# Buffers and completion semaphores for the final gather of expert result rows, and its pacing against the combining sums

A Trainium2 kernel in raw Bass, reviewed for correctness before it was run.

## The reference

~~~python
import math
import jax, jax.numpy as jnp
from jax import lax
import numpy as np
D_MODEL = 1024
BATCH = 1
SEQ = 512
DEPTH = 1
POOL_WIDTH = 512
POOL_WINDOWS = (2, 4, 8, 16)
POOL_GROUPS = 4
POOL_GROUP_DIM = POOL_WIDTH // POOL_GROUPS
SGU_WIDTH = 512
SGU_CHUNK = 128
SGU_HEADS = 4
SGU_HEAD_DIM = SGU_WIDTH // SGU_HEADS
SSM_WIDTH = 512
SSM_GROUP_DIM = 16
SSM_GROUPS = SSM_WIDTH // SSM_GROUP_DIM
SSM_STATE = 64
N_BRANCHES = 3
BRANCH_WIDTH = 512
IN_COLS = POOL_WIDTH + 2 * SGU_WIDTH + SSM_WIDTH + N_BRANCHES * D_MODEL
N_GROUPS = 4
EXPERTS_PER_GROUP = 8
N_EXPERTS = N_GROUPS * EXPERTS_PER_GROUP
EXPERT_TOP_K = 2
D_EXPERT = D_MODEL // 2
EPS = 1e-6
kernel_name = "hybrid_pool_sgu_s5_hmoe"
F32 = jnp.float32
def rmsnorm(x, g):
    xf = x.astype(F32)
    y = xf * lax.rsqrt(jnp.mean(xf * xf, axis=-1, keepdims=True) + EPS)
    return (y * g.astype(F32)).astype(x.dtype)
def layernorm(x, g, b):
    xf = x.astype(F32)
    mu = jnp.mean(xf, axis=-1, keepdims=True)
    var = jnp.mean(jnp.square(xf - mu), axis=-1, keepdims=True)
    y = (xf - mu) * lax.rsqrt(var + EPS)
    return (y * g.astype(F32) + b.astype(F32)).astype(x.dtype)
def pool_mixer(xa, pool_w, pool_scale):
    B_, L, _ = xa.shape
    xf = xa.astype(F32)
    maxw = POOL_WINDOWS[-1]
    cs = jnp.cumsum(xf, axis=1)
    cp = jnp.pad(cs, ((0, 0), (maxw + 1, 0), (0, 0)))
    pos = jnp.arange(L)
    outs = []
    for gi, w in enumerate(POOL_WINDOWS):
        ch = slice(gi * POOL_GROUP_DIM, (gi + 1) * POOL_GROUP_DIM)
        count = jnp.minimum(pos + 1, w).astype(F32)[:, None]
        win_sum = cp[:, maxw + 1:maxw + 1 + L, ch] - cp[:, maxw + 1 - w:maxw + 1 - w + L, ch]
        outs.append(win_sum / count - xf[..., ch])
    diff = jnp.stack(outs, axis=2)
    y = jnp.einsum('blgc,gcd->blgd', diff, pool_w.astype(F32)).reshape(B_, L, POOL_WIDTH)
    return (y * pool_scale.astype(F32)).astype(xa.dtype)
def sgu_mixer(xb, ln_g, ln_b, w_s, b_s):
    z = jax.nn.gelu(xb)
    u, v = jnp.split(z, 2, axis=-1)
    v = layernorm(v, ln_g, ln_b)
    B_, L, _ = v.shape
    n_chunks = L // SGU_CHUNK
    v = v.reshape(B_, n_chunks, SGU_CHUNK, SGU_HEADS, SGU_HEAD_DIM)
    mask = jnp.tril(jnp.ones((SGU_CHUNK, SGU_CHUNK), dtype=bool))[None]
    w = jnp.where(mask, w_s, jnp.zeros_like(w_s))
    s = jnp.einsum('hts,bnshc->bnthc', w, v) + b_s.T[None, None, :, :, None]
    return u * s.reshape(B_, L, SGU_WIDTH)
def _ssm_combine(e1, e2):
    a1, b1 = e1
    a2, b2 = e2
    return a1 * a2, a2 * b1 + b2
def s5_mixer(xc, a_re, a_im, log_dt, b_re, b_im, c_re, c_im, d_skip, glu_w, glu_b):
    B_, L, _ = xc.shape
    lam = lax.complex(a_re.astype(F32), a_im.astype(F32))
    dt = jnp.exp(log_dt.astype(F32))[:, None]
    lam_bar = jnp.exp(lam * dt)
    b = lax.complex(b_re.astype(F32), b_im.astype(F32))
    b_bar = ((lam_bar - 1.0) / lam)[..., None] * b
    c = lax.complex(c_re.astype(F32), c_im.astype(F32))
    u = xc.astype(F32).reshape(B_, L, SSM_GROUPS, SSM_GROUP_DIM)
    bu = jnp.einsum('blgc,gpc->blgp', u.astype(jnp.complex64), b_bar)
    a = jnp.broadcast_to(lam_bar, bu.shape)
    _, states = lax.associative_scan(_ssm_combine, (a, bu), axis=1)
    y = jnp.einsum('blgp,gcp->blgc', states, c).real
    y = y + d_skip.astype(F32).reshape(SSM_GROUPS, SSM_GROUP_DIM) * u
    y = jax.nn.gelu(y.reshape(B_, L, SSM_WIDTH))
    y = y * jax.nn.sigmoid(y @ glu_w.astype(F32) + glu_b.astype(F32))
    return y.astype(xc.dtype)
def hier_moe(h, rg_w, rg_b, re_w, re_b, w_gate, w_up, w_down):
    B_, L, D = h.shape
    t = h.reshape(-1, D)
    g_logits = (t @ rg_w + rg_b).astype(F32)
    g_probs = jax.nn.softmax(g_logits, axis=-1)
    g_val, g_idx = lax.top_k(g_probs, 1)
    e_logits = (t @ re_w + re_b).astype(F32).reshape(-1, N_GROUPS, EXPERTS_PER_GROUP)
    e_sel = jnp.take_along_axis(e_logits, g_idx[:, :, None], axis=1)[:, 0]
    e_val, e_idx = lax.top_k(e_sel, EXPERT_TOP_K)
    e_w = jax.nn.softmax(e_val, axis=-1) * g_val
    global_idx = g_idx * EXPERTS_PER_GROUP + e_idx
    combine = jnp.einsum('tk,tke->te', e_w,
                         jax.nn.one_hot(global_idx, N_EXPERTS, dtype=F32)).astype(h.dtype)
    out = jnp.zeros_like(t)
    for e in range(N_EXPERTS):
        y = (jax.nn.silu(t @ w_gate[e]) * (t @ w_up[e])) @ w_down[e]
        out = out + combine[:, e:e + 1] * y
    return out.reshape(B_, L, D)
def setup_inputs(seed: int = 0) -> dict:
    key = jax.random.key(seed)
    ks = jax.random.split(key, 32)
    nrm = jax.random.normal
    D = D_MODEL
    G, P, C = SSM_GROUPS, SSM_STATE, SSM_GROUP_DIM
    x = nrm(ks[0], (BATCH, SEQ, D), F32)
    norm_mix_g = 1.0 + 0.02 * nrm(ks[1], (DEPTH, D), F32)
    w_in = nrm(ks[2], (DEPTH, D, IN_COLS), F32) * D ** -0.5
    b_gate = 0.02 * nrm(ks[3], (DEPTH, N_BRANCHES * D), F32)
    pool_w = nrm(ks[4], (DEPTH, POOL_GROUPS, POOL_GROUP_DIM, POOL_GROUP_DIM), F32) * POOL_GROUP_DIM ** -0.5
    pool_scale = 1.0 + 0.02 * nrm(ks[5], (DEPTH, POOL_WIDTH), F32)
    sgu_ln_g = 1.0 + 0.02 * nrm(ks[6], (DEPTH, SGU_WIDTH), F32)
    sgu_ln_b = 0.02 * nrm(ks[7], (DEPTH, SGU_WIDTH), F32)
    sgu_w = 0.5 * nrm(ks[8], (DEPTH, SGU_HEADS, SGU_CHUNK, SGU_CHUNK), F32) * SGU_CHUNK ** -0.5
    sgu_b = 1.0 + 0.02 * nrm(ks[9], (DEPTH, SGU_HEADS, SGU_CHUNK), F32)
    ssm_a_re = -0.5 + 0.01 * nrm(ks[10], (DEPTH, G, P), F32)
    ssm_a_im = math.pi * jnp.arange(P, dtype=F32)[None, None, :] + 0.01 * nrm(ks[11], (DEPTH, G, P), F32)
    ssm_log_dt = jax.random.uniform(ks[12], (DEPTH, G), F32, math.log(1e-3), math.log(1e-1))
    ssm_b_re = nrm(ks[13], (DEPTH, G, P, C), F32) * (0.5 / C) ** 0.5
    ssm_b_im = nrm(ks[14], (DEPTH, G, P, C), F32) * (0.5 / C) ** 0.5
    ssm_c_re = nrm(ks[15], (DEPTH, G, C, P), F32) * (0.5 / P) ** 0.5
    ssm_c_im = nrm(ks[16], (DEPTH, G, C, P), F32) * (0.5 / P) ** 0.5
    ssm_d = nrm(ks[17], (DEPTH, SSM_WIDTH), F32)
    glu_w = nrm(ks[18], (DEPTH, SSM_WIDTH, SSM_WIDTH), F32) * SSM_WIDTH ** -0.5
    glu_b = 0.02 * nrm(ks[19], (DEPTH, SSM_WIDTH), F32)
    w_branch = nrm(ks[20], (DEPTH, N_BRANCHES, BRANCH_WIDTH, D), F32) * BRANCH_WIDTH ** -0.5
    w_out = nrm(ks[21], (DEPTH, D, D), F32) * D ** -0.5
    norm_ffn_g = 1.0 + 0.02 * nrm(ks[22], (DEPTH, D), F32)
    router_group_w = nrm(ks[23], (DEPTH, D, N_GROUPS), F32) * D ** -0.5
    router_group_b = 0.01 * nrm(ks[24], (DEPTH, N_GROUPS), F32)
    router_expert_w = nrm(ks[25], (DEPTH, D, N_EXPERTS), F32) * D ** -0.5
    router_expert_b = 0.01 * nrm(ks[26], (DEPTH, N_EXPERTS), F32)
    exp_w_gate = nrm(ks[27], (DEPTH, N_EXPERTS, D, D_EXPERT), F32) * D ** -0.5
    exp_w_up = nrm(ks[28], (DEPTH, N_EXPERTS, D, D_EXPERT), F32) * D ** -0.5
    exp_w_down = nrm(ks[29], (DEPTH, N_EXPERTS, D_EXPERT, D), F32) * D_EXPERT ** -0.5
    norm_final_g = 1.0 + 0.02 * nrm(ks[30], (D,), F32)
    return {"x": x, "norm_mix_g": norm_mix_g, "w_in": w_in, "b_gate": b_gate,
            "pool_w": pool_w, "pool_scale": pool_scale,
            "sgu_ln_g": sgu_ln_g, "sgu_ln_b": sgu_ln_b, "sgu_w": sgu_w, "sgu_b": sgu_b,
            "ssm_a_re": ssm_a_re, "ssm_a_im": ssm_a_im, "ssm_log_dt": ssm_log_dt,
            "ssm_b_re": ssm_b_re, "ssm_b_im": ssm_b_im, "ssm_c_re": ssm_c_re, "ssm_c_im": ssm_c_im,
            "ssm_d": ssm_d, "glu_w": glu_w, "glu_b": glu_b,
            "w_branch": w_branch, "w_out": w_out, "norm_ffn_g": norm_ffn_g,
            "router_group_w": router_group_w, "router_group_b": router_group_b,
            "router_expert_w": router_expert_w, "router_expert_b": router_expert_b,
            "exp_w_gate": exp_w_gate, "exp_w_up": exp_w_up, "exp_w_down": exp_w_down,
            "norm_final_g": norm_final_g}
def reference(x, norm_mix_g, w_in, b_gate, pool_w, pool_scale, sgu_ln_g, sgu_ln_b, sgu_w, sgu_b,
              ssm_a_re, ssm_a_im, ssm_log_dt, ssm_b_re, ssm_b_im, ssm_c_re, ssm_c_im, ssm_d,
              glu_w, glu_b, w_branch, w_out, norm_ffn_g, router_group_w, router_group_b,
              router_expert_w, router_expert_b, exp_w_gate, exp_w_up, exp_w_down, norm_final_g):
    B_, L, D = x.shape
    a_end = POOL_WIDTH
    b_end = a_end + 2 * SGU_WIDTH
    c_end = b_end + SSM_WIDTH
    for l in range(DEPTH):
        h = rmsnorm(x, norm_mix_g[l])
        proj = h @ w_in[l]
        ya = pool_mixer(proj[..., :a_end], pool_w[l], pool_scale[l])
        yb = sgu_mixer(proj[..., a_end:b_end], sgu_ln_g[l], sgu_ln_b[l], sgu_w[l], sgu_b[l])
        yc = s5_mixer(proj[..., b_end:c_end], ssm_a_re[l], ssm_a_im[l], ssm_log_dt[l],
                      ssm_b_re[l], ssm_b_im[l], ssm_c_re[l], ssm_c_im[l], ssm_d[l],
                      glu_w[l], glu_b[l])
        ys = jnp.stack([ya, yb, yc], axis=2)
        branches = jnp.einsum('blkc,kcd->blkd', ys, w_branch[l])
        gates = jax.nn.sigmoid(proj[..., c_end:].reshape(B_, L, N_BRANCHES, D)
                               + b_gate[l].reshape(N_BRANCHES, D))
        merged = jnp.sum(gates * branches, axis=2)
        x = x + merged @ w_out[l]
        h2 = rmsnorm(x, norm_ffn_g[l])
        x = x + hier_moe(h2, router_group_w[l], router_group_b[l], router_expert_w[l],
                         router_expert_b[l], exp_w_gate[l], exp_w_up[l], exp_w_down[l])
    return rmsnorm(x, norm_final_g)
_drawn_inputs = setup_inputs
def setup_inputs(seed=0):
    import zlib
    import numpy as np
    out = dict(_drawn_inputs(seed))
    spreads = {}
    factors = {'b_gate': 4.864,
     'pool_scale': 10.935,
     'sgu_ln_g': 42.133,
     'sgu_ln_b': 45.098,
     'sgu_b': 17.909,
     'ssm_a_re': 64.0,
     'ssm_a_im': 25.816,
     'ssm_log_dt': 22.056,
     'ssm_b_re': 28.352,
     'ssm_b_im': 34.88,
     'ssm_c_re': 29.752,
     'ssm_c_im': 46.248,
     'glu_b': 54.973,
     'router_group_b': 33.712,
     'router_expert_b': 18.471,
     'norm_final_g': 21.139,
     'norm_ffn_g': 4.989,
     'glu_w': 5.353}
    for name, (base, spread) in spreads.items():
        noise = np.random.default_rng([zlib.crc32(name.encode()), seed]).standard_normal(out[name].shape)
        drawn = base * np.exp(spread * noise) if base else spread * noise
        out[name] = __import__('jax').numpy.asarray(drawn.astype(out[name].dtype))
    for name, factor in factors.items():
        out[name] = (out[name] * factor).astype(out[name].dtype)
    return out
~~~

## The kernel before

This version passed the check below.

Parts that the change does not touch are left out, as marked.

~~~python
from contextlib import ExitStack
import math
import numpy as np
import concourse.bass as bass
from concourse import mybir
F32 = mybir.dt.float32
F32R = mybir.dt.float32r
I32 = mybir.dt.int32
U32 = mybir.dt.uint32
ALU = mybir.AluOpType
ACT = mybir.ActivationFunctionType
X = mybir.AxisListType.X
P = 128
T = 512
NT = T // P
D = 1024
KD = D // P
W = 512
MW = W // P
EPS = 1e-6
G = 32
Q = G // 2
S = 64
CH = 16
J = 8
NC = T // J
NE = 32
F = 512
KF = F // P
CAP = 64
NOV = 2 * T // CAP - 2
NB = 2 * NE + NOV
BIG = 3.0e38
MAGIC = 12582912.0
C_SSM, C_V, C_POOL, C_U = 1536, 1024, 0, 512
GATE_STEPS = [(half, k) for k in range(3) for half in range(2)]
WIN_COLS = [C_SSM, C_POOL, C_U, C_V] + [2048 + k * D + half * W for half, k in GATE_STEPS]
PRM = ["are", "aim", "ldt", "dt", "r", "th", "n", "n2", "t1", "t2", "t3", "thr", "nhalf", "s", "c", "cosm1",
# ... lines 39 to 67 left out
def trunk(nc, x, norm_mix_g, w_in, b_gate, pool_w, pool_scale, sgu_ln_g, sgu_ln_b, sgu_w, sgu_b,
# ... lines 69 to 72 left out
    xc_d = nc.dram_tensor("xc_scratch", (W, T), F32, kind="Internal").ap()
    y_d = nc.dram_tensor("y_scratch", (W, T), F32, kind="Internal").ap()
    h2_d = nc.dram_tensor("h2_scratch", (T, D), F32, kind="Internal").ap()
    tok_d = nc.dram_tensor("token_of_slot", (NB * CAP, 1), F32, kind="Internal").ap()
    res_d = nc.dram_tensor("result_rows", (NB * CAP, D), F32, kind="Internal").ap()
    with ExitStack() as ctx:
        ctx.enter_context(nc.allow_non_contiguous_dma(reason="small parameter vectors"))
        def sb(name, shape, dt=F32):
            return ctx.enter_context(nc.sbuf_tensor(name, shape, dt))
        def sem(name):
            return ctx.enter_context(nc.semaphore(name))
        ps = ctx.enter_context(nc.psum_tensor("ps", [P, 8, 512], F32))
        base = (nc.sbuf_base + 31) // 32 * 32
        ring = sb("ring", [P, 6, 4096])
        xb = sb("xb", [P, 4096])
        hb = sb("hb", [P, 4096])
# ... lines 89 to 91 left out
        vb = sb("vb", [P, 2048])
        mb = sb("mb", [P, 4096])
        late = sb("late", [P, 2048])
        lng = late[:, 0:W]
# ... lines 96 to 99 left out
        def overlaid(name, shape, floats):
            return nc.alloc_sbuf_tensor_at(name, shape, F32R, offset=base + 4 * floats)
        O_X, O_H, O_A, O_U, O_C = (4096 * 6 + d for d in (0, 4096, 8192, 10240, 12288))
        O_LATE = 4096 * 6 + 8192 + 4 * 2048 + 4096
        h_hi, h_lo = overlaid("h_hi", [P, KD, T], O_X), overlaid("h_lo", [P, KD, T], O_H)
        y_hi = overlaid("y_hi", [P, MW, T], O_LATE)
        y_lo = [overlaid(f"y_lo{k}", [P, MW, T], at) for k, at in enumerate((O_A, O_U, O_C))]
        SW = W // 2
        wg_hi, wg_lo, wb_hi, wb_lo = ([overlaid(f"{n}{s}", [P, k, SW], 4096 * 2 + 6144 * s + at) for s in range(2)]
                                      for n, k, at in (("wg_hi", KD, 0), ("wg_lo", KD, 2048), ("wb_hi", MW, 4096), ("wb_lo", MW, 5120)))
        prm = sb("prm", [P, len(PRM), Q])
        pw_re = sb("pw_re", [P, J + 1, Q])
# ... lines 112 to 124 left out
        idx_now = sb("idx_now", [CAP, 4], U32)
        row_u = sb("row_u", [P, 8], U32)
        wts = sb("wts", [P, 8])
        ovi = sb("ovi", [1, NOV + 1], I32)
        second = sb("second", [1, 2, NE], I32)
        BG, GB, PSC, DSK, GMX, GFF, GFX = 0, 24, 28, 32, 36, 44, 52
        x3 = xb[:].rearrange("p (i d) -> p i d", i=NT)
        toep = xb[:].rearrange("p (g n) -> p g n", g=G)
        hT = hb[:].rearrange("p (k t) -> p k t", k=KD)
        A = ab[:].rearrange("p (m t) -> p m t", m=MW)
        U = ub[:].rearrange("p (m t) -> p m t", m=MW)
        C = cb[:].rearrange("p (m t) -> p m t", m=MW)
        V = vb[:].rearrange("p (m t) -> p m t", m=MW)
        M = mb[:].rearrange("p (k t) -> p k t", k=KD)
        slot_k = [ring[:, s].rearrange("p (k n) -> p k n", k=KD) for s in range(6)]
        slot_h = [ring[:, s].rearrange("p (k n) -> p k n", k=KF) for s in range(6)]
        spare = ring[:, 2:5].rearrange("p s n -> p (s n)")
        NCP = Q * (J + 1) * CH
        cp_re = spare[:, 0:NCP].rearrange("p (q j c) -> p q j c", q=Q, j=J + 1)
# ... lines 144 to 150 left out
        ctmp = spare[:, o + 2048:o + 2048 + NCP]
        btT = [ring[:, 5, Q * P * r:Q * P * (r + 1)].rearrange("p (q n) -> p q n", q=Q) for r in range(2)]
        u8v = u8.rearrange("p (g c) -> p g c", g=G)
        y8v = y8.rearrange("p (g c) -> p g c", g=G)
# ... lines 155 to 160 left out
        PAD = 16
        win = [tmp6[:, (PAD + T) * i:(PAD + T) * (i + 1)] for i in range(2)]
        bt_pre = [mb[:, Q * P * r:Q * P * (r + 1)].rearrange("p (q j c) -> p q j c", q=Q, j=J) for r in range(2)]
        ker = mb[0:CH].rearrange("p (g n) -> p g n", g=G)
        gluw = mb[:, 2048:4096].rearrange("p (k n) -> p k n", k=MW)
        b_raw = [ub[:, 256 * r:256 * (r + 1)].rearrange("p (q c) -> p q c", q=Q) for r in range(2)]
        b_bar = [ub[:, 512 + 256 * r:768 + 256 * r].rearrange("p (q c) -> p q c", q=Q) for r in range(2)]
# ... lines 168 to 171 left out
        ldt_nat = vb[0:Q, 1024:1026]
        wb_slot = [ring[:, 5, 2048 * i:2048 * (i + 1)].rearrange("p (k n) -> p k n", k=MW) for i in range(2)]
        rw = vb[:, 0:KD * 36].rearrange("p (k n) -> p k n", k=KD)
        sig = [vb[:, 512 + 512 * i:1024 + 512 * i] for i in range(2)]
# ... lines 176 to 187 left out
        def table(*shape):
# ... lines 189 to 194 left out
            if len(shape) == 3:
                a = a.rearrange("p (a b c) -> p a b c", a=shape[0], b=shape[1])
            return a
        GE = NE // 4
        logits_zone = hb[:, 3072:3072 + NT * 36].rearrange("p (i n) -> p i n", i=NT)
        zones[1][1] += NT * 36
        R = {name: table(*shape) for name, shape in {
# ... lines 202 to 208 left out
        def c_(name):
            return prm[:, PRM.index(name)]
        x_in = [sem(f"x_in{i}") for i in range(NT)]
        params_in, consts_in, b_in = sem("params_in"), sem("consts_in"), sem("b_in")
        win_in = [sem(f"win_in{s}") for s in range(2)]
        wb_in = [sem(f"wb_in{s}") for s in range(2)]
        glu_in, router_in = sem("glu_in"), sem("router_in")
        x_again = sem("x_again")
        xc_stored, u8_in, y_stored, yT_in, ker_in = (sem(n) for n in ("xc_stored", "u8_in", "y_stored", "yT_in", "ker_in"))
        bank_full = [sem(f"bank_full{b}") for b in range(8)]
        bank_out = [sem(f"bank_out{b}") for b in range(8)]
        ident_ready, sgw_masked, ldt_spread, consts_made = (sem(n) for n in ("ident_ready", "sgw_masked", "ldt_spread", "consts_made"))
        gp_step, dve_step = sem("gp_step"), sem("dve_step")
        ssq_ready, std_ready, xn_ready = sem("ssq_ready"), sem("std_ready"), sem("xn_ready")
        dt_ready, angle_ready, act_prm = sem("dt_ready"), sem("angle_ready"), sem("act_prm")
        cp_ready, btpre_ready = sem("cp_ready"), sem("btpre_ready")
        var_ready, vstd_ready, vn_ready = sem("var_ready"), sem("vstd_ready"), sem("vn_ready")
        toep_zero, diff_ready, st_ready = sem("toep_zero"), sem("diff_ready"), sem("st_ready")
        ych_ready, yg_ready, yc_ready = sem("ych_ready"), sem("yg_ready"), sem("yc_ready")
        h_hi_ready, h_lo_ready, w_hi_ready, w_lo_ready, y_hi_ready, y_lo_ready = (
            sem(n) for n in ("h_hi_ready", "h_lo_ready", "w_hi_ready", "w_lo_ready", "y_hi_ready", "y_lo_ready"))
        merge_mul, merge_done, masks_ready = sem("merge_mul"), sem("merge_done"), sem("masks_ready")
        ssq2_ready, std2_ready, h2_ready = sem("ssq2_ready"), sem("std2_ready"), sem("h2_ready")
        h2_stored = [sem(f"h2_stored{i}") for i in range(2)]
        onehot_ready, exp_in, exp_out, exp2_in, exp2_out = (sem(n) for n in ("onehot_ready", "exp_in", "exp_out", "exp2_in", "exp2_out"))
        tok_zero, rows_ready, tok_scattered, tok_in = sem("tok_zero"), sem("rows_ready"), sem("tok_scattered"), sem("tok_in")
        out_stored, gfin_in, sums_ready, ssq3_ready, std3_ready, outrow_ready = (
            sem(n) for n in ("out_stored", "gfin_in", "sums_ready", "ssq3_ready", "std3_ready", "outrow_ready"))
        over_zero = sem("over_zero")
        fin_step = sem("fin_step")
        passed = sem("passed")
        picked = [sem(f"picked{i}") for i in range(2)]
        idx_ready, ov_ready, idx_copied, ov_idx_copied = (sem(n) for n in ("idx_ready", "ov_ready", "idx_copied", "ov_idx_copied"))
        KINDS = ("gate", "up", "down")
        def per_side(name):
            return [sem(f"{name}{b}") for b in range(2)]
        ew_in = [{k: sem(f"{k}_weights_in{b}") for k in KINDS} for b in range(2)]
        done = [{k: sem(f"{k}_done{b}") for k in KINDS} for b in range(2)]
        xg_in, xt_full, xgT_ready, silu_ready = per_side("xg_in"), per_side("xt_full"), per_side("xgT_ready"), per_side("silu_ready")
        act_ready, at_full, actT_ready = per_side("act_ready"), per_side("at_full"), per_side("actT_ready")
        res_ready, res_stored = per_side("res_ready"), per_side("res_stored")
        done2 = {k: sem(f"second_{k}_done") for k in KINDS}
        (xg2_in, xt2_full, xgT2_ready, silu2_ready, act2_ready, at2_full, actT2_ready, res2_ready, res2_stored,
         idx2_copied, results_stored) = (
            sem("second_" + n) for n in ("xg_in", "xt_full", "xgT_ready", "silu_ready", "act_ready", "at_full",
                                         "actT_ready", "res_ready", "res_stored", "idx_copied",
                                         "results_stored"))
        ov_w, ov_done = sem("ov_weights_in"), {k: sem(f"ov_{k}_done") for k in KINDS}
        (ov_xg_in, ov_xt_full, ov_xgT_ready, ov_silu_ready, ov_act_ready, ov_at_full, ov_actT_ready, ov_res_ready,
         ov_res_stored) = (sem("ov_" + n) for n in ("xg_in", "xt_full", "xgT_ready", "silu_ready", "act_ready",
                                                    "at_full", "actT_ready", "res_ready", "res_stored"))
        def full(eng, name):
            b, n = place[name]
            eng.wait_ge(bank_full[b], n)
            return ps[:, b]
        def taken(eng, name):
            b, n = place[name]
            eng.wait_ge(bank_out[b], n)
        def out_of(name):
            return bank_out[place[name][0]]
        block = ctx.enter_context(nc.Block())
        EW = ({"gate": 2, "up": 3, "down": 4}, {"gate": 5, "up": 0, "down": 1})
        TURNS = NE // 2
        w_src = {"gate": exp_w_gate[0].rearrange("e (p k) n -> e p (k n)", p=P),
                 "up": exp_w_up[0].rearrange("e (p k) n -> e p (k n)", p=P),
                 "down": exp_w_down[0].rearrange("e (k p) n -> e p k n", p=P)}
# ... lines 275 to 277 left out
        HALF = F // 2
        def weights(eng, b, kind, e, signal):
            src = w_src[kind][e] if isinstance(e, int) else w_src[kind][bass.ds(e, 1)]
            dst = ring[:, EW[b][kind]]
            if kind == "down":
                dst = slot_h[EW[b][kind]]
                if not isinstance(e, int):
                    src = src.rearrange("e p k n -> p (e k) n")
# ... lines 286 to 288 left out
        xg2, res2 = vb[0:CAP, 0:D], cb[:, 1536:2048]
        def turn_x(pe, rows):
            pe.sem_inc(passed, 1)
            v = rows.rearrange("t (p k) -> t k p", k=KD)
            for k in range(KD):
                t = nc.tensor.transpose(xt_bank[:, k], v[:, k], ident[0:CAP, 0:CAP])
            return t
        def hidden(b, kind, bank):
            w = slot_k[EW[b][kind]]
            for k in range(KD):
                for h in range(2):
                    t = nc.tensor.matmul(ps[CAP * h:CAP * (h + 1), bank, 0:HALF], xgT[b][:, k],
                                         w[:, k, HALF * h:HALF * (h + 1)], start=k == 0, stop=k == KD - 1)
            return t
        def turn_act(b):
            for j in range(2):
                t = nc.tensor.transpose(at_bank[:, j], act_[b][:, P * j:P * (j + 1)], ident[:])
            return t
        def down(b, bank):
            w = slot_h[EW[b]["down"]]
            for n, (h, j) in enumerate((h, j) for h in range(2) for j in range(2)):
                for c in range(2):
                    t = nc.tensor.matmul(ps[CAP * c:CAP * (c + 1), bank], actT[b][:, j, CAP * h:CAP * (h + 1)],
                                         w[:, 2 * h + j, W * c:W * (c + 1)], start=n == 0, stop=n == 3)
            return t
        def gain(b):
            return nc.vector.tensor_tensor(xgT[b], xt_bank, cols[:, GFX:GFX + KD].unsqueeze(2).to_broadcast((P, KD, CAP)), ALU.mult)
        def store_rows(eng, src, block, signal):
            for c in range(2):
                eng.dma_start(res_d[bass.ds(block * CAP, CAP), W * c:W * (c + 1)],
                              src[CAP * c:CAP * (c + 1)]).then_inc(signal, 16)
        def second_of(eng, e):
            at = [second[0:1, c, e:e + 1] if isinstance(e, int) else second[0:1, c, bass.ds(e, 1)] for c in range(2)]
            return eng.value_load(at[0], min_val=0, max_val=1), eng.value_load(at[1], min_val=0, max_val=NE)
        def each_over(eng, body):
            n = eng.value_load(ovi[0:1, NOV:NOV + 1], min_val=0, max_val=NOV)
            with eng.If(n > 0):
                body(0, True)
            with eng.Fori(1, NOV) as o_:
                with eng.If(n > o_):
                    body(o_, False)
            return n
        def experts_sync(sp):
            full(sp, ("br", 5, MW - 1))
            for kind in KINDS:
                weights(sp, 0, kind, 0, ew_in[0][kind])
            weights(sp, 1, "gate", 1, ew_in[1]["gate"])
            full(sp, ("o", NT - 1, 1))
            for kind in ("up", "down"):
# ... lines 338 to 356 left out
            def over(o_, first):
                e = sp.value_load(ovi[0:1, bass.ds(o_, 1)] if not first else ovi[0:1, 0:1], min_val=0, max_val=NE - 1)
                for kind in KINDS:
                    if not first:
# ... lines 361 to 363 left out
            for i in range(NT):
                sp.wait_ge(outrow_ready, i + 1)
                sp.dma_start(out[0, i * P:(i + 1) * P, :], x3[:, i]).then_inc(out_stored, 16)
            sp.wait_ge(out_stored, 16 * NT)
        def experts_tensor(pe):
# ... lines 369 to 375 left out
            def turn(i, first):
                for b in range(2):
                    for kind, bank in (("gate", B_GATE), ("up", B_UP)):
                        pe.wait_ge(ew_in[b][kind], i * 16 + 16)
                        if kind == "gate":
                            pe.wait_ge(xgT_ready[b], i + 1)
                        hidden(b, kind, bank).then_inc(done[b][kind], 1)
# ... lines 383 to 392 left out
                    with pe.If(flag > 0):
                        pe.wait_ge(xg2_in, before * 16 + 16)
                        turn_x(pe, xg2).then_inc(xt2_full, 1)
                        pe.wait_ge(xgT2_ready, before + 1)
                        hidden(b, "gate", B_GATE).then_inc(done2["gate"], 1)
                        hidden(b, "up", B_UP).then_inc(done2["up"], 1)
                        pe.wait_ge(act2_ready, before + 1)
# ... lines 400 to 407 left out
            def over(o_, first):
# ... lines 409 to 414 left out
                if first:
                    pe.wait_ge(res_ready[0], TURNS)
                hidden(0, "gate", B_GATE).then_inc(ov_done["gate"], 1)
                hidden(0, "up", B_UP).then_inc(ov_done["up"], 1)
                pe.wait_ge(ov_act_ready, o_ + 1)
# ... lines 420 to 425 left out
        def experts_vector(v):
            v.wait_ge(xt_full[0], 1)
            gain(0).then_inc(xgT_ready[0], 1)
            def turn(i, first):
                for b in range(2):
                    v.wait_ge(silu_ready[b], i + 1)
                    v.wait_ge(done[b]["up"], i + 1)
                    if not first:
                        v.wait_ge(at_full[b], i)
                    nc.vector.tensor_tensor(act_[b], silu[b], ps[:, B_UP, 0:HALF], ALU.mult).then_inc(act_ready[b], 1)
                    v.wait_ge(xt_full[1 - b], i + 1 + b)
                    if b == 1 or not first:
# ... lines 438 to 440 left out
                    if not first:
                        v.wait_ge(done[b]["down"], i)
                    nc.vector.tensor_copy(actT[b], at_bank).then_inc(actT_ready[b], 1)
                    flag, before = second_of(v, i * 2 + b)
                    with v.If(flag > 0):
                        v.wait_ge(xt2_full, before + 2)
                        gain(b).then_inc(xgT2_ready, 1)
                        v.wait_ge(silu2_ready, before + 1)
                        v.wait_ge(done2["up"], before + 1)
                        nc.vector.tensor_tensor(act_[b], silu[b], ps[:, B_UP, 0:HALF], ALU.mult).then_inc(act2_ready, 1)
                        v.wait_ge(at2_full, before + 1)
                        nc.vector.tensor_copy(actT[b], at_bank).then_inc(actT2_ready, 1)
            turn(0, True)
            with v.Fori(1, TURNS) as i:
                turn(i, False)
            def over(o_, first):
                v.wait_ge(ov_xt_full, o_ + 1)
                if first:
                    v.wait_ge(done[0]["up"], TURNS)
                gain(0).then_inc(ov_xgT_ready, 1)
                v.wait_ge(ov_silu_ready, o_ + 1)
                v.wait_ge(ov_done["up"], o_ + 1)
                nc.vector.tensor_tensor(act_[0], silu[0], ps[:, B_UP, 0:HALF], ALU.mult).then_inc(ov_act_ready, 1)
                v.wait_ge(ov_at_full, o_ + 1)
                if first:
                    v.wait_ge(done[0]["down"], TURNS)
                nc.vector.tensor_copy(actT[0], at_bank).then_inc(ov_actT_ready, 1)
            each_over(v, over)
            v.wait_ge(gfin_in, 16)
            for i in range(NT):
                rows = [mb[:, 2048 * (i % 2) + 1024 * c:2048 * (i % 2) + 1024 * (c + 1)] for c in range(2)]
                v.wait_ge(picked[i % 2], 32 * (i // 2 + 1))
                for c in range(2):
                    s = nc.vector.scalar_tensor_tensor(x3[:, i], rows[c], wts[:, NT * c + i:NT * c + i + 1], x3[:, i],
                                                       ALU.mult, ALU.add)
                    s.then_inc(sums_ready, 1)
                    v.wait_ge(sums_ready, 2 * i + c + 1)
                v.wait_ge(std3_ready, i + 1)
                nc.vector.reciprocal(stat[:, 24 + i:25 + i], stat[:, 20 + i:21 + i]).then_inc(fin_step, 1)
                v.wait_ge(fin_step, i + 1)
                nc.vector.scalar_tensor_tensor(x3[:, i], x3[:, i], stat[:, 24 + i:25 + i], hb[:, 0:D],
                                               ALU.mult, ALU.mult).then_inc(outrow_ready, 1)
        def experts_scalar(act):
            def results(dst, bank, block, full_sem, full_n, ready, ready_n, stored, stored_n):
                act.wait_ge(full_sem, full_n)
                if stored_n is not None:
                    act.wait_ge(stored, stored_n)
                nc.scalar.copy(dst, ps[:, bank]).then_inc(ready, 1)
                act.wait_ge(ready, ready_n)
                store_rows(act, dst, block, stored)
            def turn(i, first):
                for b in range(2):
                    act.wait_ge(done[b]["gate"], i + 1)
                    if not first:
                        act.wait_ge(act_ready[b], i)
                    nc.scalar.activation(silu[b], ps[:, B_GATE, 0:HALF], ACT.Silu).then_inc(silu_ready[b], 1)
                    results(res[b], B_RES[b], i * 2 + b, done[b]["down"], i + 1, res_ready[b], i + 1, res_stored[b],
                            None if first else i * 32)
                    flag, before = second_of(act, i * 2 + b)
                    with act.If(flag > 0):
                        act.wait_ge(done2["gate"], before + 1)
                        nc.scalar.activation(silu[b], ps[:, B_GATE, 0:HALF], ACT.Silu).then_inc(silu2_ready, 1)
                        results(res2, B_RES2, i * 2 + (b + NE), done2["down"], before + 2, res2_ready, before + 1,
                                res2_stored, before * 32 + 1)
            act.wait_ge(ov_ready, 1)
            act.sem_inc(res2_stored, 1)
            turn(0, True)
            with act.Fori(1, TURNS) as i:
                turn(i, False)
            def over(o_, first):
                act.wait_ge(ov_done["gate"], o_ + 1)
                if first:
                    act.wait_ge(act_ready[0], TURNS)
                else:
                    act.wait_ge(ov_act_ready, o_)
                nc.scalar.activation(silu[0], ps[:, B_GATE, 0:HALF], ACT.Silu).then_inc(ov_silu_ready, 1)
                if first:
                    act.wait_ge(res_stored[0], TURNS * 32)
                results(res[0], B_RES[0], o_ + 2 * NE, ov_done["down"], o_ + 1, ov_res_ready, o_ + 1, ov_res_stored, None if first else o_ * 32)
            each_over(act, over)
            flag, before = second_of(act, NE - 1)
            act.wait_ge(res2_stored, (flag + before) * 32 + 1)
            act.sem_inc(results_stored, 1)
            for i in range(NT):
                act.wait_ge(sums_ready, 2 * i + 2)
                nc.scalar.activation(ring[:, 0, 0:D], x3[:, i], ACT.Square, accum_out=stat[:, 16 + i:17 + i]).then_inc(ssq3_ready, 1)
                act.wait_ge(ssq3_ready, i + 1)
                nc.scalar.activation(stat[:, 20 + i:21 + i], stat[:, 16 + i:17 + i], ACT.Sqrt, scale=1.0 / D,
                                     bias=eps).then_inc(std3_ready, 1)
        def gather_rows(dst, table_, idx, signal):
            nc.gpsimd.indirect_dma_start(dst, None, table_, bass.IndirectOffsetOnAxis(ap=idx, axis=0)).then_inc(signal, 16)
        def experts_gpsimd(gp):
            gp.wait_ge(idx_ready, 1)
            for s in range(2):
                gp.wait_ge(h2_stored[s], 16 * 2)
            def fetch(e, b, count, signal, copied, side):
                src = idx_u[:, e:e + 1] if isinstance(e, int) else idx_u[:, bass.ds(e, 1)]
                nc.gpsimd.tensor_copy(idx_now[:, side:side + 1], src).then_inc(copied, 1)
                gp.wait_ge(copied, count)
                gp.sem_inc(passed, 1)
                gather_rows(xg[b] if b is not None else xg2, h2_d, idx_now[:, side:side + 1], signal)
            def fetch_second(e):
                flag, before = second_of(gp, e)
                with gp.If(flag > 0):
                    gp.wait_ge(xt2_full, before + 1)
                    gp.sem_inc(passed, 1)
                    fetch(e + NE, None, before + 1, xg2_in, idx2_copied, 3)
            gp.wait_ge(ov_ready, 1)
            for b in range(2):
                fetch(b, b, b + 1, xg_in[b], idx_copied, b)
            with gp.Fori(1, TURNS) as i:
                for b in range(2):
                    fetch_second(i * 2 + (b - 2))
                    gp.wait_ge(xt_full[b], i)
                    fetch(i * 2 + b, b, i * 2 + b + 1, xg_in[b], idx_copied, b)
            fetch_second(NE - 2)
            gp.wait_ge(xt_full[0], TURNS)
            fetch(NE, 0, NE + 1, xg_in[0], idx_copied, 0)
            fetch_second(NE - 1)
            gp.wait_ge(xt_full[0], TURNS + 1)
            def over(o_, first):
                if not first:
                    gp.wait_ge(ov_xt_full, o_)
                fetch(o_ + 2 * NE, 0, o_ + 1, ov_xg_in, ov_idx_copied, 2)
            n = each_over(gp, over)
            gp.wait_ge(results_stored, 1)
            for b in range(2):
                gp.wait_ge(res_stored[b], TURNS * 32)
            with gp.If(n > 0):
                gp.wait_ge(ov_res_stored, n * 32)
                gp.sem_inc(passed, 1)
            for i in range(NT):
                if i >= 2:
                    gp.wait_ge(sums_ready, 2 * (i - 2) + 2)
                for c in range(2):
                    gather_rows(mb[:, 2048 * (i % 2) + 1024 * c:2048 * (i % 2) + 1024 * (c + 1)], res_d,
                                row_u[:, NT * c + i:NT * c + i + 1], picked[i % 2])
        @block.sync
        def _(sp):
            for i, a in enumerate((ssm_a_re, ssm_a_im)):
                sp.dma_start(par_nat[:, i].rearrange("q (two p) -> q two p", two=2),
                             a[0].rearrange("(two q) p -> q two p", two=2)).then_inc(params_in, 16)
            sp.dma_start(ldt_nat, ssm_log_dt[0].rearrange("(two q) -> q two", two=2)).then_inc(params_in, 16)
            for r, c in enumerate((ssm_c_re, ssm_c_im)):
                for t in range(2):
                    sp.dma_start(c_nat[r][:, t].rearrange("p (two s) -> p two s", two=2),
                                 c[0].rearrange("(two t q) c s -> t (q c) two s", two=2, t=2)[t]).then_inc(params_in, 16)
            sp.dma_start(sgw_nat, sgu_w[0].rearrange("h t s -> t h s")).then_inc(params_in, 16)
            for i in range(NT):
                sp.dma_start(x3[:, i], x[0, i * P:(i + 1) * P, :]).then_inc(x_in[i], 16)
            def load_win(n, last=None):
                if last:
                    full(sp, last)
                src = (w_in[0][:, WIN_COLS[n]:WIN_COLS[n] + W] if n < 10 else w_out[0][:, (n - 10) * W:(n - 9) * W])
                sp.dma_start(slot_k[n % 2], src.rearrange("(k p) n -> p k n", p=P)).then_inc(win_in[n % 2], 16)
            def load_wb(n, last=None):
                half, k = GATE_STEPS[n]
                if last:
                    full(sp, last)
                sp.dma_start(wb_slot[n % 2], w_branch[0, k][:, half * W:(half + 1) * W].rearrange(
                    "(k p) n -> p k n", p=P)).then_inc(wb_in[n % 2], 16)
            sp.dma_start(cols[:, GMX:GMX + KD], norm_mix_g[0].rearrange("(k p) -> p k", p=P)).then_inc(b_in, 16)
            for r, b in enumerate((ssm_b_re, ssm_b_im)):
                for two in range(2):
# ... lines 605 to 608 left out
            sp.dma_start(cols[:, BG:BG + 24], b_gate[0].rearrange("(k p) -> p k", p=P)).then_inc(consts_in, 16)
            for at, v, k in ((GB, glu_b, 4), (PSC, pool_scale, 4), (DSK, ssm_d, 4), (GFF, norm_ffn_g, KD)):
                sp.dma_start(cols[:, at:at + k], v[0].rearrange("(k p) -> p k", p=P)).then_inc(consts_in, 16)
            sp.dma_start(cols[:, GFX:GFX + KD], norm_ffn_g[0].rearrange("(p k) -> p k", p=P)).then_inc(consts_in, 16)
            sp.dma_start(poolw, pool_w[0].rearrange("g c d -> c g d")).then_inc(consts_in, 16)
# ... lines 614 to 629 left out
            for r in range(0, n_rows, 4 * P):
                n = min(4 * P, n_rows - r)
                sp.dma_start(res_d[NE * CAP + r:NE * CAP + r + n, :].rearrange("(p r) d -> p (r d)", r=4),
                             xb[0:n // 4, :]).then_inc(over_zero, 16)
            sp.wait_ge(over_zero, 16 * ((n_rows + 4 * P - 1) // (4 * P)))
# ... lines 635 to 656 left out
            full(sp, ("gt", 5, MW - 1))
            sp.dma_start(x3, x[0].rearrange("(i p) d -> p i d", p=P)).then_inc(x_again, 16)
            experts_sync(sp)
        @block.tensor
        def _(pe):
            def start(name):
                b, n = place[name]
                if n > 1:
                    pe.wait_ge(bank_out[b], n - 1)
                return ps[:, b]
            def end(name, ins):
                ins.then_inc(bank_full[place[name][0]], 1)
            def turn(name, ins_, ready=None):
                bank, at = start(name), 0
                for a in ins_:
                    n, w = a.shape[0], a.shape[1]
                    t = nc.tensor.transpose(bank[0:w, at:at + n], a, ident[0:n, 0:n])
                    at += n
                end(name, t)
            def product(name, pairs, cols_=512):
# ... lines 677 to 687 left out
            for i in range(NT):
                pe.wait_ge(xn_ready, i + 1)
                for h in range(2):
                    turn(("x", i, h), [x3[:, i, (4 * h + k) * P:(4 * h + k + 1) * P] for k in range(4)])
            taken(pe, ("x", NT - 1, 1))
            def channels(tag, n):
# ... lines 694 to 703 left out
            for i in range(8):
                bank = start(("k", i))
                for g in range(4 * i, 4 * i + 4):
                    rows, q = slice(S * (g // Q), S * (g // Q + 1)), g % Q
                    o_ = bank[0:CH, P * (g % 4):P * (g % 4 + 1)]
                    nc.tensor.matmul(o_, b_bar[0][rows, q], cp_re[rows, q, 0:J].rearrange("p j c -> p (j c)"), start=True, stop=False)
                    t = nc.tensor.matmul(o_, b_bar[1][rows, q], cp_im[rows, q, 0:J].rearrange("p j c -> p (j c)"), start=False, stop=True)
                end(("k", i), t)
            pe.wait_ge(u8_in, 16 * J)
# ... lines 713 to 724 left out
            for i in range(4):
                bank = start(("y", i))
                for g in range(8 * i, 8 * i + 8):
                    rows, q = slice(S * (g // Q), S * (g // Q + 1)), g % Q
                    o_ = bank[:, NC * (g % 8):NC * (g % 8 + 1)]
                    nc.tensor.matmul(o_, toep[:, g], u8v[:, g], start=True, stop=False)
                    nc.tensor.matmul(o_, cp_re[rows, q, 1:J + 1].rearrange("p j c -> p (j c)"), st_re[rows, q], start=False, stop=False)
                    t = nc.tensor.matmul(o_, cp_im[rows, q, 1:J + 1].rearrange("p j c -> p (j c)"), st_im[rows, q], start=False, stop=True)
                end(("y", i), t)
# ... lines 734 to 794 left out
        def _(act):
            def copy_out(name, dst, rows=P, cols_=512):
                nc.scalar.copy(dst, full(act, name)[0:rows, 0:cols_]).then_inc(out_of(name), 1)
            copy_out("par", prm[:, 0:3].rearrange("p n q -> p (n q)"), cols_=48)
            copy_out("ct", ub[:, 1024:1536])
# ... lines 800 to 879 left out
            for i in range(NT):
                taken(act, ("o", i, 1))
                nc.scalar.activation(cb[:, 0:1024], x3[:, i], ACT.Square, accum_out=stat[:, 8 + i:9 + i]).then_inc(ssq2_ready, 1)
                act.wait_ge(ssq2_ready, i + 1)
                nc.scalar.activation(stat[:, 12 + i:13 + i], stat[:, 8 + i:9 + i], ACT.Sqrt, scale=1.0 / D,
# ... lines 885 to 891 left out
        def _(v):
# ... lines 893 to 942 left out
            for i in range(NT):
                vv.tensor_scalar(x3[:, i], x3[:, i], stat[:, 28 + i:29 + i], None, ALU.mult).then_inc(xn_ready, 1)
                if i >= 1:
                    spread_out(i - 1)
# ... lines 947 to 1094 left out
            def normed(i):
                v.wait_ge(std2_ready, i + 1)
                then(vv.reciprocal(stat[:, 50 + i:51 + i], stat[:, 12 + i:13 + i]))
                if i >= 2:
                    v.wait_ge(h2_stored[i % 2], 16)
                    full(v, ("rt", i - 2, 1))
                vv.tensor_scalar(h2n[i % 2], x3[:, i], stat[:, 50 + i:51 + i], None, ALU.mult).then_inc(h2_ready, 1)
            def routed(i):
                for h in range(2):
# ... lines 1104 to 1173 left out
            for c, m in enumerate((M1, M2)):
                then(mul(R["pick"], R["row"], m))
                then(vv.tensor_reduce(R["rowf"][:, c:c + 1].rearrange("p a i -> p i a"), R["pick"], X, ALU.add))
            vv.tensor_copy(row_u[:], R["rowf"].rearrange("p c i -> p (c i)")).then_inc(rows_ready, 1)
            so = (1, NOV, NE)
            then(vv.tensor_tensor(R["le"][0:1], R["incl"][0:1].unsqueeze(1).to_broadcast(so),
# ... lines 1180 to 1245 left out
INPUTS = ["x", "norm_mix_g", "w_in", "b_gate", "pool_w", "pool_scale", "sgu_ln_g", "sgu_ln_b", "sgu_w", "sgu_b",
# ... lines 1247 to 1249 left out
def kernel(**inputs):
# ... lines 1251 to 1254 left out
    for name in INPUTS:
        a = np.ascontiguousarray(inputs[name])
        arrays[f"in_{name}"] = a
        args.append(nc.dram_tensor(f"in_{name}", a.shape, mybir.dt.from_np(a.dtype), kind="ExternalInput").ap())
    args.append(nc.dram_tensor("out", (1, T, D), F32, kind="ExternalOutput").ap())
# ... lines 1260 to 1263 left out
~~~

## The change

The last stage gathers two expert result rows per token and adds them, weighted, to the residual before the final norm. The change gives each of the four token tiles its own landing area: two in `mb` and two in the ring slot that held the odd experts' gate weights, which is idle by then. Each tile also gets its own `picked` semaphore. The Pool queue can therefore issue all eight gathers back to back, without waiting for the Vector engine's sums to release a buffer.

~~~diff
--- before.py
+++ after.py
@@ -236,9 +236,9 @@
             sem(n) for n in ("out_stored", "gfin_in", "sums_ready", "ssq3_ready", "std3_ready", "outrow_ready"))
         over_zero = sem("over_zero")
         fin_step = sem("fin_step")
         passed = sem("passed")
-        picked = [sem(f"picked{i}") for i in range(2)]
+        picked = [sem(f"picked{i}") for i in range(NT)]
         idx_ready, ov_ready, idx_copied, ov_idx_copied = (sem(n) for n in ("idx_ready", "ov_ready", "idx_copied", "ov_idx_copied"))
         KINDS = ("gate", "up", "down")
         def per_side(name):
             return [sem(f"{name}{b}") for b in range(2)]
@@ -467,12 +467,11 @@
                 nc.vector.tensor_copy(actT[0], at_bank).then_inc(ov_actT_ready, 1)
             each_over(v, over)
             v.wait_ge(gfin_in, 16)
             for i in range(NT):
-                rows = [mb[:, 2048 * (i % 2) + 1024 * c:2048 * (i % 2) + 1024 * (c + 1)] for c in range(2)]
-                v.wait_ge(picked[i % 2], 32 * (i // 2 + 1))
+                v.wait_ge(picked[i], 32)
                 for c in range(2):
-                    s = nc.vector.scalar_tensor_tensor(x3[:, i], rows[c], wts[:, NT * c + i:NT * c + i + 1], x3[:, i],
+                    s = nc.vector.scalar_tensor_tensor(x3[:, i], picked_rows(i, c), wts[:, NT * c + i:NT * c + i + 1], x3[:, i],
                                                        ALU.mult, ALU.add)
                     s.then_inc(sums_ready, 1)
                     v.wait_ge(sums_ready, 2 * i + c + 1)
                 v.wait_ge(std3_ready, i + 1)
@@ -526,8 +525,11 @@
                 nc.scalar.activation(ring[:, 0, 0:D], x3[:, i], ACT.Square, accum_out=stat[:, 16 + i:17 + i]).then_inc(ssq3_ready, 1)
                 act.wait_ge(ssq3_ready, i + 1)
                 nc.scalar.activation(stat[:, 20 + i:21 + i], stat[:, 16 + i:17 + i], ACT.Sqrt, scale=1.0 / D,
                                      bias=eps).then_inc(std3_ready, 1)
+        def picked_rows(i, c):
+            at = D * (2 * (i % 2) + c)
+            return (mb if i < 2 else ring[:, EW[1]["gate"]])[:, at:at + D]
         def gather_rows(dst, table_, idx, signal):
             nc.gpsimd.indirect_dma_start(dst, None, table_, bass.IndirectOffsetOnAxis(ap=idx, axis=0)).then_inc(signal, 16)
         def experts_gpsimd(gp):
             gp.wait_ge(idx_ready, 1)
@@ -569,13 +571,10 @@
             with gp.If(n > 0):
                 gp.wait_ge(ov_res_stored, n * 32)
                 gp.sem_inc(passed, 1)
             for i in range(NT):
-                if i >= 2:
-                    gp.wait_ge(sums_ready, 2 * (i - 2) + 2)
                 for c in range(2):
-                    gather_rows(mb[:, 2048 * (i % 2) + 1024 * c:2048 * (i % 2) + 1024 * (c + 1)], res_d,
-                                row_u[:, NT * c + i:NT * c + i + 1], picked[i % 2])
+                    gather_rows(picked_rows(i, c), res_d, row_u[:, NT * c + i:NT * c + i + 1], picked[i])
         @block.sync
         def _(sp):
             for i, a in enumerate((ssm_a_re, ssm_a_im)):
                 sp.dma_start(par_nat[:, i].rearrange("q (two p) -> q two p", two=2),
~~~

## The check

The check is the build for the chip, then a run in the instruction-level simulator with its race detector on. The run must end, and the outputs must be finite and agree with the reference within bounds. The ways it can end:

A. it passes
B. a data race: two accesses to the same memory (SBUF, PSUM or DRAM) that nothing orders, a PSUM bank conflict among them
C. a semaphore race: a wait that different increments can meet, or an increment or clear that is not ordered with a wait and can change what the wait sees
D. deadlock or hang: instructions wait on each other for ever, whether the build finds the cycle, the simulator stops, or the run times out
E. NaN or inf turns up in an output or on the way
F. wrong values: finite, but they differ from the reference by more than the check allows
G. a read of memory that was never written or still holds another tile's data, or an access out of bounds
H. the build refuses the kernel: no space, an operand or instruction that the hardware rules do not allow, or a check of the builder such as low-precision accumulation
I. the chip stops the program with an error

## The review, before the run

**Landing areas.** `picked_rows(i, c)` starts at `D * (2 * (i % 2) + c)`, which gives 0, 1024, 2048 and 3072. Tiles 0 and 1 fill `mb` exactly as before. Tiles 2 and 3 fill `ring[:, EW[1]["gate"]]`, which is slot 5, columns 0 to 4095. The eight areas are disjoint, so the removed wait on `sums_ready` protected a reuse that no longer exists.

**Slot 5: old readers against the new DMA writes.** This place deserves the least trust.
- The old readers are the `hidden(1, "gate", ...)` matmuls, in the normal turns and in the conditional second pass.
- The last normal turn raises `done[1]["gate"]` to 16. ScalarE waits for it through `act.wait_ge(done[b]["gate"], i + 1)` with i = 15.
- If the second pass runs, ScalarE also executes `act.wait_ge(done2["gate"], before + 1)`.
- Both waits precede `act.sem_inc(results_stored, 1)` in ScalarE's program.
- Pool executes `gp.wait_ge(results_stored, 1)` before any gather. The chain PE to ScalarE to Pool to DMA is closed, whether or not any `If` is taken.

**Slot 5: other writers.**
- The weight DMA for the last odd expert completes before PE's wait on `ew_in[1]["gate"]`, so the same chain covers it.
- The visible overflow compute uses `hidden(0, ...)`, hence slots 2, 3 and 4 of `EW[0]`.
- The ScalarE scratch output `ring[:, 0, 0:D]` is slot 0.
- The `wg_*` and `wb_*` overlays span floats 8192 to 20479, that is slots 2 to 4.
- `btT` and `wb_slot` do live in slot 5, but they belong to earlier phases. The first expert load into that slot already had to follow them.
- Part of the SP weight loop is not shown. A prefetch into slot 5 beyond expert 31 would break this, but no visible consumer exists for one.

**New data: writer to reader.** Each `picked[i]` receives two gathers of 16, and Vector waits for 32. That value requires both transfers in full. The Trainium skill's DMA page (DMA: Bandwidth & Descriptors) warns that transfers in flight on a shared semaphore can satisfy a wait early; here no other tile's gather can add to the count.

**`sums_ready`.** Vector alone increments it, twice per tile. Vector itself and ScalarE still wait for 2i+c+1 and 2i+2. Dropping the Pool waiter removes no increment.

**`res_d`.** Every gather still follows the waits on `results_stored`, both `res_stored[b]` at 16 × 32 = 512, and `ov_res_stored` at `n * 32` when n > 0. The removed wait came after all of these and carried no ordering for `res_d`.

**Deadlock.** Pool now waits on less. Vector waits on `picked[i]`, which depends only on Pool's unconditional issues. No new edge can close a cycle.

**Build.**
- `picked_rows` is defined after `experts_vector`, but that function calls it only when the engine blocks are emitted, so the name is bound.
- `mb` is a tensor handle and `ring[:, 5]` is an AP of [128, 4096]. Both accept the two-dimensional slice, as `bank[0:w, at:at + n]` does elsewhere.
- The gather destination is [128, 1024] F32 with unit inner step. Only the partition row length differs from before.
- The semaphores named in the source rise from 153 to 155, under the 256 on the core, of which some are reserved; the count the builder reserves is not visible.

**In-flight volume.** Eight gathers of 128 rows of 4 KiB can now be outstanding. That is about 1024 row copies and looks modest for the software queue.

**Numerics and initialisation.** The rows, weights and order of the two additions are unchanged. Each gather writes all 128 partitions and all 1024 columns that are then read.

Chances: A 0.88, B 0.05, C 0.01, D 0.01, E 0.005, F 0.015, G 0.01, H 0.015, I 0.005.

Forecast: A

## The result

The version passed the check.

## Which parts matter

Each of these was run through the same check:

- the change without its part at lines 240 to 240 (from `picked = [sem(f"picked{i}") for i in range(2)]`) of the kernel before: was refused by the build ("IndexError: list index out of range /   line 1259, in kernel: trunk(nc, *args) /   line 890, in trunk: @block.vector")
- the change without its part at lines 471 to 474 (from `rows = [mb[:, 2048 * (i % 2) + 1024 * c:2048 * (i % 2) + 1024 * (c + 1`) of the kernel before: deadlocked ("DeadlockException: Deadlock detected! / simulate(): machine quiescent with 13 timeline(s) still parked — deadlock: /   core 0 I-3486: parked on DeviceAcquire { device: Engine { engine: Activation, component: WAIT_STAGE }, role: OTHER, parts: DeviceParts { mask: 65535, mode: 0 } }")
- the change without its part at lines 573 to 577 (from `if i >= 2:`) of the kernel before: deadlocked ("DeadlockException: Deadlock detected! / simulate(): machine quiescent with 13 timeline(s) still parked — deadlock: /   core 0 I-3486: parked on DeviceAcquire { device: Engine { engine: Activation, component: WAIT_STAGE }, role: OTHER, parts: DeviceParts { mask: 65535, mode: 0 } }")

## Why

The change is safe because every new landing area is idle before its gather is issued, and because the new semaphores are raised and awaited under the same indices.

**Landing areas.** `at = D * (2 * (i % 2) + c)` gives 0, 1024, 2048 and 3072. Tiles 0 and 1 use `mb`, and tiles 2 and 3 use `ring[:, EW[1]["gate"]]`, which is slot 5. The eight areas are disjoint, so the deleted `gp.wait_ge(sums_ready, 2 * (i - 2) + 2)` has no reuse left to guard.

**Slot 5.** Its last visible readers are the `hidden(1, "gate", ...)` matmuls. Two chains order them before Pool's gathers:
- Pool waits `gp.wait_ge(res_stored[b], TURNS * 32)`. For b = 1 that store follows ScalarE's wait on `done[1]["down"]` at 16. PE runs the gate matmuls of that turn before the down matmuls.
- A second pass raises `done2["gate"]`, which ScalarE awaits inside its `If`. That wait precedes `act.sem_inc(results_stored, 1)`, and Pool waits on `results_stored`.

Had `picked_rows` chosen slot 0, ScalarE's scratch output `ring[:, 0, 0:D]` would have shared it with a tile's rows, with nothing ordering ScalarE's first two writes against that tile's gather (not run). A gather placed before the wait on `results_stored` would have lost the second chain (not run).

**Semaphore counts.** Each tile receives two gathers of 16 on `picked[i]`, and Vector waits for 32. With any one of the three edits that carry this protocol left out, the kernel failed in the runs above.
- **Old list of two.** The build stops with "IndexError: list index out of range" under `@block.vector`. The first index out of range there is tile 2's `picked[i]`.
- **Old consumer.** Pool's loop has no wait inside it, so it raises each of the four semaphores to 32 and ends. Vector's trips 0 and 1 pass. Trip 2 waits `picked[i % 2]` for `32 * (i // 2 + 1)`, which is `picked[0]` at 64. It stays at 32 for ever. `sums_ready` stops at 4, so ScalarE's trip 2 waits for 6 and SP waits for `outrow_ready` at 3.
- **Old producer.** Pool's trips 2 and 3 wait for `sums_ready` at 2 and 4, which Vector's trips 0 and 1 supply. Pool then raises `picked[0]` and `picked[1]` to 64 and ends. Vector's trip 2 waits for `picked[2]` at 32, and nothing raises it.

In both deadlocks the tool text names an instruction parked on the Activation engine. That fits ScalarE waiting behind Vector, but the text does not name the semaphore.

**Stored rows.** All gathers stay after the waits on `results_stored`, both `res_stored[b]` and `ov_res_stored`. The deleted wait ordered nothing in `res_d`.

**What is not settled.** Part of SP's weight loop is left out above, so that it never prefetches into slot 5 too late rests on the passing run and not on a visible line. The runs do not show which of the conditional second and overflow passes were taken. No run isolates the choice of slot 5, and none leaves out the new helper alone. No timing is shown, so any gain from removing the wait is unmeasured.

## On a chip

All eight indirect gathers can now be outstanding on the Pool queue, where the old wait held back the later ones. The Trainium skill's page Debugging Trainium Hangs lists too many descriptors for the Pool queue's SBUF carveout as a cause of hangs, and nothing shown gives the count for these gathers, so a chip run must show that the queue absorbs them.

## The review in hindsight

The forecast was right. Two steps decided it: closing the chain from PE through ScalarE to Pool for slot 5, and counting two increments of 16 against a wait for 32 on each `picked[i]`. The review correctly called slot 5 the place to trust least, and it said openly that part of the SP loop was not visible.

One step is weaker than it reads: "That is about 1024 row copies and looks modest for the software queue." It compares the number with no capacity, so it supports nothing about a chip. The slot 5 argument for the normal turns holds as given; a second route runs through Pool's wait on `res_stored[1]` at 512.

The review's deadlock paragraph named Pool's fewer waits and Vector's wait on `picked[i]`. The runs show that a hang follows when the producer or the consumer alone keeps the old indexing of `picked`. The review's own count already covered that.

## What to carry to other kernels

When a shared completion semaphore is split into one per buffer, change the list, the producer's index, the consumer's index and the awaited count together. In the runs above, an old list failed at build, and leaving either side old deadlocked; by the counts above that happens at the third tile, the first whose semaphore or target differs. When a reuse wait is deleted because buffers were added, find the last earlier readers and writers of each borrowed buffer, name the waits that put them before the new write, and check that nothing else writes the buffer until the new data is read.
